# A change to a kernel

A Trainium2 kernel in raw Bass. Each change is traced through the code before it is run; then its result is given, and at the end why.

## The inputs

From the reference program:

~~~python
D_MODEL = 1024
BATCH = 1
SEQ = 1024
DEPTH = 1
DEC_BATCH = 8
DEC_SEQ = 1
PAST_LEN = 4096
PAGE_SIZE = 128
MLA_HEADS = 8
MLA_NOPE = 64
MLA_ROPE = 32
MLA_VDIM = 64
MLA_Q_RANK = 256
MLA_KV_RANK = 128
MLA_SCALE = (MLA_NOPE + MLA_ROPE) ** -0.5
ROPE_THETA = 10000.0
Q_BLOCK = 128
GLA_HEADS = 4
GLA_DK = 64
GLA_DV = 128
GLA_GATE_RANK = 16
GLA_TAU = 16.0
GLA_CHUNK = 64
MLA_WIDTH = MLA_HEADS * MLA_VDIM
GLA_WIDTH = GLA_HEADS * GLA_DV
MIX_WIDTH = MLA_WIDTH + GLA_WIDTH
IN_SPLITS = (MLA_Q_RANK, MLA_KV_RANK, MLA_ROPE, MLA_WIDTH, GLA_HEADS * GLA_DK, GLA_HEADS * GLA_DK, GLA_WIDTH, GLA_GATE_RANK, GLA_WIDTH)
IN_WIDTH = MLA_Q_RANK + MLA_KV_RANK + MLA_ROPE + MLA_WIDTH + 2 * GLA_HEADS * GLA_DK + GLA_WIDTH + GLA_GATE_RANK + GLA_WIDTH
DEEPNORM_ALPHA = (2 * DEPTH) ** 0.25
DEEPNORM_BETA = (8 * DEPTH) ** -0.25
NORM_EPS = 1e-6
kernel_name = "hybrid_mla_gla_deepnorm_adaln_step"
F32 = jnp.float32
~~~

The reference program's inputs, by name, type and shape:

~~~text
x_prompt: float32 [1, 1024, 1024]
x_sample: float32 [8, 1, 1024]
cache_kv_latent: float32 [1, 320, 128, 128]
cache_k_rope: float32 [1, 320, 128, 32]
state_gla: float32 [1, 8, 4, 64, 128]
page_table: int32 [8, 32]
c_prompt: float32 [1, 1024]
c_sample: float32 [8, 1024]
w_ada: float32 [1, 1024, 3072]
b_ada: float32 [1, 3072]
w_in: float32 [1, 1024, 2480]
q_norm_g: float32 [1, 256]
w_uq: float32 [1, 256, 768]
kv_norm_g: float32 [1, 128]
w_uk: float32 [1, 128, 8, 64]
w_uv: float32 [1, 128, 8, 64]
w_gate_up: float32 [1, 16, 256]
b_gate: float32 [1, 256]
gla_norm_g: float32 [1, 4, 128]
w_out: float32 [1, 1024, 1024]
ln_g: float32 [1, 1024]
ln_b: float32 [1, 1024]
~~~

## The kernel

This version passes the check below. Parts that the changes do not touch are left out, as marked.

~~~python
from contextlib import ExitStack
import numpy as np
import concourse.bass as bass
from concourse import mybir
F32 = mybir.dt.float32
F32R = mybir.dt.float32r
I32 = mybir.dt.int32
U8 = mybir.dt.uint8
ALU = mybir.AluOpType
ACT = mybir.ActivationFunctionType
AX_X = mybir.AxisListType.X
P = 128
D = 1024
SEQ = 1024
NB = 8
PAST, PAGE = 4096, 128
H, NOPE, ROPE, VD = 8, 64, 32, 64
QK = NOPE + ROPE
QR, KVR = 256, 128
GH, DK, DV, GR = 4, 64, 128, 16
W_CQ, W_CKV, W_KR, W_GM, W_GQ, W_GK, W_GV, W_GL, W_GG, W_END = (
# ... lines 22 to 24 left out
MLA_SCALE = float(QK) ** -0.5
GLA_SCALE = float(DK) ** -0.5
TAU = 16.0
T = SEQ // P
KT = D // P
CHUNKS = ((0, W_GM), (W_GM, W_GQ), (W_GQ, W_GV), (W_GG, W_END), (W_GV + 256, W_GG), (W_GV, W_GV + 256))
WIDTH = tuple(b - a for a, b in CHUNKS)
NCH = len(CHUNKS)
HALF = SEQ // 2
LEVELS = 7
WIDE = 2
ROWS = 16
SUBS = PAGE // ROWS
# ... lines 38 to 44 stand in the diff
LN_EXP_SET = 6
def shape_constants():
    r = np.arange(P)
    c = {}
    c["ident"] = np.eye(P, dtype=np.float32)
# ... lines 50 to 93 left out
def hybrid_step(nc, a, o):
    with ExitStack() as ctx:
        def sb(name, shape, dt=F32):
            return ctx.enter_context(nc.sbuf_tensor("s_" + name, shape, dt))
# ... lines 98 to 118 left out
        ident = sb("ident", [P, P])
        after = sb("after", [P, P])
# ... lines 121 to 133 left out
        F, F_parts, w_uq = in_turn(("front", [P, 2 * H * QK], F32), ("front_parts", [P, 2 * H * QK], F32R), ("w_uq", [P, 2, H * QK], F32))
# ... lines 135 to 146 left out
        banks = ctx.enter_context(nc.psum_tensor("banks", [P, 8, 512], F32))
        taken = [0]
        def carve(n, *dims, rows=P, at=None, region=None):
            region = C if region is None else region
            start = taken[0] if at is None else at
            taken[0] = start + n
            v = region[0:rows, start:start + n]
            if len(dims) > 1:
                names = "abcd"[:len(dims)]
                v = v.rearrange(f"p ({' '.join(names)}) -> p {' '.join(names)}",
                                **{k: d for k, d in zip(names, dims)})
            return v
# ... lines 159 to 168 left out
        carve(512, region=F)
# ... lines 170 to 222 left out
        S = carve(2 * DV, 2, DV)
# ... lines 224 to 226 left out
        sums_raw = carve((LEVELS + 1) * P, at=taken[0], region=act_flat)
# ... lines 228 to 230 left out
        assert taken[0] <= 4 * SEQ
        LAT, RO = ROWS * KVR, ROWS * ROPE
        def slab(t):
            return z[:, t, W_GV:W_GV + SEQ]
        q_tok = z[:, 1, W_GV:W_GV + H * QK]
        q_rt = z[:, 1, W_GV + H * QK:W_GV + H * (QK + ROPE)]
        Pm = [slab(3), slab(4), slab(0)]
# ... lines 238 to 245 stand in the diff
        qlw = carve(NB * 56, NB, 56)
        qrw = carve(NB * 32, NB, 32)
        o_new = carve(NB * (KVR + 1), NB, KVR + 1, rows=H)
        s_gmT = carve(4 * NB, 4, NB)
        nm = carve(NB * SPLITS, NB, SPLITS)
# ... lines 251 to 258 left out
        assert taken[0] <= MLA_AT + 3 * D, taken[0]
# ... lines 260 to 277 left out
        assert taken[0] <= 2 * LAT
        s_ss = sb("s_ss", [NB, 8])
        w_ukT = carve(H * P, H, P, rows=NOPE)
        assert taken[0] <= MLA_AT
        s_kz = [carve(2 * 256, 2, 256, at=2 * LAT + 512 * i, rows=NB) for i in range(2)]
        zr = z_flat
        taken[0] = 3 * W_END
# ... lines 285 to 292 stand in the diff
        p_s = [carve(P, region=zr) for _ in range(2)]
        pick = carve(2 * (P + 32), 2, P + 32, region=zr)
        assert taken[0] <= FIRST_KEYS[0] * W_END + W_GV
        taken[0] = 4 * W_END
        pTx.append(carve(4 * 4 * 40, 4, 4, 40, region=zr))
        lat.append(carve(LAT, region=zr))
        kro.append(carve(RO, region=zr))
        kroT1 = carve(4 * P, 4, P, region=zr)
        assert taken[0] <= FIRST_KEYS[1] * W_END + W_GV
        taken[0] = FIRST_KEYS[1] * W_END + W_GV + SEQ
        lat.append(carve(LAT, region=zr))
        kro.append(carve(RO, region=zr))
        latT1 = carve(4 * 512, 4, 512, region=zr)
        assert taken[0] <= T * W_END, taken[0]
# ... lines 307 to 315 stand in the diff
        selw = carve(NB * SPLITS * 32, NB, SPLITS, 32, region=zr)
        assert taken[0] <= W_END + W_GV
        taken[0] = W_END + W_GV + SEQ
        wt = carve(NB * SPLITS, NB, SPLITS, region=zr)
        nmin = carve(NB, region=zr)
# ... lines 321 to 324 left out
        o_q = carve(2 * KVR, 2, KVR, region=zr)
        oT_lat = carve(2 * P, 2, P, region=zr)
        assert taken[0] <= 2 * W_END + 680
        pt_i = ctx.enter_context(nc.sbuf_tensor("s_pt", [P, NSTEPS], I32))
        idx = ctx.enter_context(nc.sbuf_tensor("s_idx", [P, NSTEPS], I32))
        idx_half = ctx.enter_context(nc.sbuf_tensor("s_idx_half", [P, 2, NSTEPS], I32))
        z_rf = z_r[:].rearrange("p t n -> p (t n)")
# ... lines 332 to 339 stand in the diff
            [carve(4 * P, 4, P, at=at, region=C_parts), carve(4 * P, 4, P, at=at + 4 * P, region=C_parts)] for at in (LAT + D, D)]
        r_t = carve(D, at=2 * LAT)
        gateP = carve(D, at=2 * LAT + D)
        x_t = carve(D, at=MLA_AT + D)
        y_t = carve(D, at=MLA_AT + 2 * D)
# ... lines 345 to 348 left out
        gateS = zs[:, 0:D]
        g_ln = z_flat[:, LAT3 + LAT:LAT3 + LAT + D]
        b_ln = z_flat[:, 3 * W_END:3 * W_END + D]
        y_samples = z_flat[0:NB, W_GQ:W_GQ + D]
# ... lines 353 to 430 left out
        sc_done = sem("sc_done")
# ... lines 432 to 441 left out
        p_pe = samp("pe_steps")
        PREP = {n: i + 1 for i, n in enumerate((
# ... lines 444 to 447 left out
        f_dm = samp("merge_steps")
        MERGE = {n: i + 1 for i, n in enumerate(("min", "gmin", "d", "selw", "half", "oq", "oT"))}
# ... lines 450 to 452 left out
        p_tabs = samp("tabs")
# ... lines 454 to 466 left out
        f_in = [samp(f"f_in{i}") for i in range(UNITS)]
        f_T = samp("f_T")
        f_Tc = samp("f_Tc")
        f_sc = samp("f_sc")
        f_mx = samp("f_mx")
        f_p = samp("f_p")
        f_pT = samp("f_pT")
        f_pTc = samp("f_pTc")
        f_o = samp("f_o")
        f_oc = samp("f_oc")
# ... lines 477 to 480 left out
        gate_b = sem("gate_b")
# ... lines 482 to 500 left out
        STEPS = [(large, (turns[:v].count("L"),)) if turns[v] == "L" else
# ... lines 502 to 541 left out
        def pieces_before(at):
            return sum(1 for other in PIECES_AT if other < at)
        def projected_before(at):
            return 2 + sum(1 for other in PROJECTED_AT if other < at)
        def turned_before(at):
# ... lines 547 to 552 stand in the diff
            return v.rearrange("p (b two s) -> p b two s", two=2, s=s)
        def keys_then_queries(t, s):
            v = kq[t % 2]
            return bass.AP(v.tensor, v.offset, [v.ap[0], [2 * s, P // s], [256 + s, 2], [1, s]])
# ... lines 557 to 562 left out
        def score_of(s, u):
            return score_bank(s)[:, 512 * u:512 * u + P * (STEPS[s][0] + 1)]
        def weights_of(s, u):
            w = P * (STEPS[s][0] + 1)
# ... lines 567 to 577 left out
        lat_half_rows = a["cache_kv_latent"].rearrange("n (s r) d -> (n s) (r d)", r=ROWS // 2)
# ... lines 579 to 597 left out
        for half in range(2):
# ... lines 599 to 611 left out
        def _(sp):
# ... lines 613 to 634 left out
            sp.dma_start(ada_gate, w_ada[:, :, 2 * D:3 * D]).then_inc(rest_in, 16)
# ... lines 636 to 660 left out
            sp.dma_start(w_uq[:], a["w_uq"].rearrange("(k p) n -> p k n", p=P)).then_inc(uq_in, 16)
            for t in range(T):
                sp.wait_ge(a_copied, 3 * t + 3)
                sp.dma_start(KTh[NOPE:QK, 1:H, P * t:P * t + P],
                             KTh[NOPE:QK, 0:1, P * t:P * t + P].to_broadcast([ROPE, H - 1, P])).then_inc(kr_in, 16)
# ... lines 666 to 669 left out
            with nc.allow_non_contiguous_dma(reason="page numbers"):
                tab = a["page_table"].rearrange("b (c g) -> g (b c)", g=PAGES)
                for g in range(PAGES):
                    sp.dma_start(pt_i[SUBS * g:SUBS * g + SUBS, :], tab[g:g + 1, :].to_broadcast([SUBS, NSTEPS])).then_inc(p_pt, 16)
            sp.wait_ge(p_out, 32)
            sp.wait_ge(S_out, 32)
            sp.dma_start(o_new[:, :, 0:KVR], o["kv_sample"][:, :, 0, :].to_broadcast([H, NB, KVR])).then_inc(p_rows, 16)
            sp.wait_ge(p_pe, PREP["qT"])
# ... lines 678 to 685 left out
            for k in range(KT):
                sp.wait_ge(sc_done, steps_of(T - 1)[k] + 1)
                sp.dma_start(w_out[:, k, :], w_out_rows[:, k, :]).then_inc(w_out_in, 16)
            sp.wait_ge(mixed, N_PAIRS_OF_HEADS)
            sp.dma_start(pick, a["c_pick"]).then_inc(p_tabs, 16)
            sp.wait_ge(f_o, NSTEPS)
            sp.wait_ge(gate_b, 2)
            sp.dma_start(g_ln, a["ln_g"].to_broadcast([P, D])).then_inc(ln_in, 16)
            sp.dma_start(b_ln, a["ln_b"].to_broadcast([P, D])).then_inc(ln_in, 16)
# ... lines 695 to 713 left out
        def _(pool):
# ... lines 715 to 737 left out
                decay_parts(t)
            pool.wait_ge(kv_out, 32)
            pool.wait_ge(a_copied, 3 * T)
            pool.wait_ge(p_norm, 1)
# ... lines 742 to 751 stand in the diff
            def keys_of(pair):
                if pair < 2:
                    pool.wait_ge(p_pe, PREP["qlat"])
                else:
                    pool.wait_ge(p_pe, PREP["kv0"] + pair - 2)
                nc.gpsimd.tensor_tensor(s_kz[pair % 2], zs[:, W_GK:W_GV].unsqueeze(1).to_broadcast([NB, 2, 256]),
                                        own8[:, 2 * pair:2 * pair + 2].unsqueeze(2).to_broadcast([NB, 2, 256]), ALU.mult).then_inc(p_kz, 1)
            for n, i in enumerate(BLOCKS):
                pool.wait_ge(qp_copied, 2 * n + 2)
                q3 = q_tok.rearrange("p (h e) -> p h e", h=H)[:, :, NOPE:QK]
# ... lines 762 to 770 left out
                if n == 0:
# ... lines 772 to 775 left out
                    nc.gpsimd.memset(nm[:, :, HALVES], -NEG).then_inc(p_padded, 1)
# ... lines 777 to 792 left out
            pool.wait_ge(sc_done, LAST_GROUP)
            gather(2)
            pool.wait_ge(p_pe, PREP["o1"])
            pool.wait_ge(p_out, 64)
            gather(0)
            pool.wait_ge(p_pe, PREP["T3"])
            gather(1)
# ... lines 800 to 814 stand in the diff
        @block.scalar
        def _(act):
            act.dma_start(CONSTS[0][0], CONSTS[0][1]).then_inc(ident_in, 16)
            for dst, src in EARLY:
# ... lines 819 to 867 left out
            def latent_norms():
                act.wait_ge(proj_copied, T)
                act.wait_ge(padded, 3)
                for t in range(T):
# ... lines 872 to 875 left out
                    nc.scalar.activation(sq_junk[:, 0:KVR], z[:, t, W_CKV:W_KR], ACT.Square, accum_out=ss[:, 1, t:t + 1]).then_inc(chain_a, 1)
# ... lines 877 to 880 left out
                nc.scalar.activation(sq_junk[0:NB, 0:KVR], zs[:, W_CKV:W_KR], ACT.Square, accum_out=s_ss[:, 1:2]).then_inc(chain_a, 1)
                act.add_instruction(mybir.InstLoadActFuncSet(name=nc.get_next_instruction_name(), act_func_set_id=LN_EXP_SET,
                                                             ins=[], outs=[]))
                nc.scalar.activation(lnss[:, 0, :], ss[:, 0, :], ACT.Ln, bias=eps_t[:], scale=1.0 / QR).then_inc(chain_a, 1)
                nc.scalar.activation(lnss[:, 1, :], ss[:, 1, :], ACT.Ln, bias=eps_t[:], scale=1.0 / KVR).then_inc(chain_a, 1)
                act.wait_ge(chain_a, 2 * T + 2)
                nc.scalar.activation(s_ss[:, 2:3], s_ss[:, 0:1], ACT.Ln, bias=eps_t[0:NB], scale=1.0 / QR).then_inc(chain_a, 1)
                nc.scalar.activation(s_ss[:, 3:4], s_ss[:, 1:2], ACT.Ln, bias=eps_t[0:NB], scale=1.0 / KVR).then_inc(chain_a, 1)
                act.wait_ge(chain_a, 2 * T + 4)
                nc.scalar.activation(rstd, lnss, ACT.Exp, scale=-0.5).then_inc(rstd_ready, 1)
                act.wait_ge(chain_a, 2 * T + 6)
                nc.scalar.activation(s_ss[:, 4:6], s_ss[:, 2:4], ACT.Exp, scale=-0.5).then_inc(p_rstd, 1)
# ... lines 893 to 921 left out
            def latent_out(t):
# ... lines 923 to 928 left out
                nc.scalar.activation(KTh[NOPE:QK, 0, P * t:P * t + P], banks[NOPE:QK, 6, 384:512], ACT.Copy).then_inc(a_copied, 1)
# ... lines 930 to 934 left out
            def latent_values_out(t):
                act.wait_ge(kv_done, t + 1)
                act.wait_ge(kdec_ready, t + 1)
                nc.scalar.activation(z[:, t, W_GQ:W_GV], banks[:, 2, :], ACT.Copy).then_inc(v_copied, 1)
# ... lines 939 to 944 left out
            def soft(t):
                n0 = n_a
                act.wait_ge(zneg_ready, t + 1)
                nc.scalar.activation(zneg, zneg, ACT.Exp).then_inc(chain_a, 1)
                act.wait_ge(chain_a, n0 + 1)
                nc.scalar.activation(zneg, zneg, ACT.Ln, bias=1.0).then_inc(lnz_ready, 1)
                return n0 + 1
            def decay(t, c):
# ... lines 953 to 956 left out
                nc.scalar.activation(es[:, 4 * half:4 * half + 4, hp, :], banks[:, hp, :].rearrange("p (l i) -> p l i", l=4),
                                     ACT.Exp, scale=1.0 / TAU).then_inc(e_ready, 1)
            def decay_rest(t):
                act.wait_ge(cum_done, 5 * t + 5)
                nc.scalar.activation(esuf, banks[:, 7, 0:256], ACT.Exp, scale=1.0 / TAU).then_inc(e_ready, 1)
# ... lines 962 to 969 left out
            def o_stats(t):
# ... lines 971 to 976 left out
                nc.scalar.activation(ss4, ss4, ACT.Ln, bias=eps_t[:], scale=1.0 / DV).then_inc(chain_a, 1)
# ... lines 978 to 980 left out
                nc.scalar.activation(rstd4, ss4, ACT.Exp, scale=-0.5).then_inc(r4_ready, 1)
# ... lines 982 to 987 left out
            def qt_half(n, q):
                act.wait_ge(qt_done, 2 * n + q + 1)
                if n >= len(QTb):
                    act.wait_ge(sc_done, steps_of(BLOCKS[n - len(QTb)])[-1] + 1)
# ... lines 992 to 1039 left out
            def samples_piece(n):
                used = 0
                if n in (PREP["q0"], PREP["q1"]):
                    q = n - PREP["q0"]
                    act.wait_ge(p_pe, n)
                    nc.scalar.activation(sq[:, 384 * q:384 * q + 384], banks[0:NB, 7, 0:384], ACT.Copy, scale=MLA_SCALE).then_inc(p_free, 1)
                if n in (PREP["wT0"], PREP["wT1"]):
                    q = n - PREP["wT0"]
                    act.wait_ge(p_pe, n)
                    nc.scalar.activation(w_ukT[:, 4 * q:4 * q + 4, :], banks[0:NOPE, 7, :].rearrange("p (h r) -> p h r", h=4), ACT.Copy).then_inc(p_free, 1)
                if n in (PREP["o0"], PREP["o1"]):
                    par = n - PREP["o0"]
                    act.wait_ge(p_pe, n)
                    nc.scalar.activation(s_o4[:, par, :], banks[:, 7, 0:256], ACT.Copy).then_inc(p_free, 1)
                if n == PREP["o"]:
                    act.wait_ge(p_pe, n)
                    nc.scalar.activation(s_o, banks[0:NB, 7, :].rearrange("p (t c) -> p t c", t=2), ACT.Copy).then_inc(p_free, 1)
                if n == PREP["wT0"]:
                    act.wait_ge(p_zn, 1)
                    nc.scalar.activation(s_zn, s_zn, ACT.Exp).then_inc(chain_a, 1)
                    act.wait_ge(chain_a, n_a + 1)
                    nc.scalar.activation(s_zn, s_zn, ACT.Ln, bias=1.0).then_inc(p_ln, 1)
                    used = 1
                if n == PREP["qT"]:
                    act.wait_ge(p_la, 1)
                    nc.scalar.activation(s_la, s_la, ACT.Exp).then_inc(p_dec, 1)
                if n == PREP["o"]:
# ... lines 1067 to 1071 left out
                    nc.scalar.activation(s_ss[:, 0:4], s_ss[:, 0:4], ACT.Ln, bias=eps_t[0:NB], scale=1.0 / DV).then_inc(chain_a, 1)
                    act.wait_ge(chain_a, n_a + 5)
                    nc.scalar.activation(s_ss[:, 4:8], s_ss[:, 0:4], ACT.Exp, scale=-0.5).then_inc(p_r4, 1)
# ... lines 1075 to 1095 left out
            def keys_out(n, j):
                act.wait_ge(f_T, turned(n, j))
                if n >= 2:
                    act.wait_ge(f_sc, n - 1)
                if j < 4:
                    nc.scalar.activation(latT(n, j), banks[:, j, :], ACT.Copy).then_inc(f_Tc, 1)
                else:
                    nc.scalar.activation(kroT[n % 2], banks[:, 4, :].rearrange("p (g t) -> p g t", g=4), ACT.Copy).then_inc(f_Tc, 1)
            def weights(n):
                act.wait_ge(f_mx, n + 1)
# ... lines 1106 to 1112 stand in the diff
            def high_mixed(t):
                nc.scalar.activation(m_hi[t % 3], mixT[:, :, P * t:P * t + P], ACT.Copy).then_inc(m_hi_ready, 1)
            for s in range(len(STEPS) + LAG):
                if s == 2:
                    act.wait_ge(gated_T, T)
                    act.wait_ge(S_out, 32)
                for place in (HEAD, TAIL):
                    if place == TAIL:
                        if s == len(STEPS):
                            act.wait_ge(qt_done, 2 * T)
                        if s >= len(STEPS):
                            for j in range(2):
                                keys_out(0, 2 * (s - len(STEPS)) + j)
                        if s >= LAG:
                            transposed_out(s - LAG)
                        if s < len(STEPS):
# ... lines 1129 to 1134 left out
                        qt_half(*TURNED_AT[s, place])
                    if piece_at(s, place):
                        n_a = samples_piece(piece_at(s, place))
            keys_out(0, 4)
# ... lines 1139 to 1166 stand in the diff
            for q in range(2):
# ... lines 1168 to 1174 stand in the diff
            def deviation(n, rows):
                act.wait_ge(y_var, n + 1)
                nc.scalar.activation(lr[0:rows, 0:1], bag[0:rows, 1:2], ACT.Ln, bias=eps_t[0:rows], scale=1.0).then_inc(chain_a, 1)
                act.wait_ge(chain_a, n_a + n + 1)
                nc.scalar.activation(lr[0:rows, 1:2], lr[0:rows, 0:1], ACT.Exp, scale=-0.5).then_inc(y_rstd, 1)
# ... lines 1180 to 1186 left out
        def _(dve):
# ... lines 1188 to 1210 left out
            def modulation_samples(half):
                part, at = slice(4 * half, 4 * half + 4), 4 * half
                nc.vector.tensor_copy(shsT[:, part, :], mt[:, :, 0, 0:NB]).then_inc(chain_d, 1)
                nc.vector.tensor_scalar(scsT[:, part, :], mt[:, :, 1, 0:NB], 1.0, None, ALU.add).then_inc(chain_d, 1)
                dve.wait_ge(chain_d, at + 2)
# ... lines 1216 to 1321 left out
            def scaled(t):
# ... lines 1323 to 1344 left out
                nc.vector.tensor_tensor(kdec[t % 2], esuf, z[:, t, W_GK:W_GV], ALU.mult).then_inc(kdec_ready, 1)
# ... lines 1346 to 1421 left out
            def samples_piece(n):
                used = 0
                if n == PREP["T1"]:
                    dve.wait_ge(p_pe, n)
# ... lines 1426 to 1433 left out
                if n == PREP["gate"]:
                    dve.wait_ge(p_pe, n)
# ... lines 1436 to 1451 left out
                if n == PREP["qT"]:
                    dve.wait_ge(p_pe, n)
# ... lines 1454 to 1459 left out
                if n == PREP["qlat"]:
                    dve.wait_ge(p_pe, n)
                    nc.vector.tensor_copy(qlw[:, :, 24:24 + H], banks[:, 7, 0:64].rearrange("p (h b) -> p b h", h=H)).then_inc(p_free, 1)
                if n == PREP["init"]:
                    dve.wait_ge(p_pe, n)
                    nc.vector.memset(o_new[:, :, KVR:KVR + 1], 1.0)
                    nc.vector.tensor_scalar(nm[0:H, :, HALVES], banks[0:H, 7, 0:NB], -1.0, None, ALU.mult).then_inc(p_free, 1)
                if n == PREP["T2"]:
                    dve.wait_ge(p_pe, n)
# ... lines 1469 to 1473 left out
                if PREP["kv0"] <= n <= PREP["kv3"]:
                    dve.wait_ge(p_pe, n)
                    dve.wait_ge(p_state_in, 32)
                    dve.wait_ge(p_free, PREP["T2"])
                    for b in range(2 * (n - PREP["kv0"]), 2 * (n - PREP["kv0"]) + 2):
                        for hp in range(2):
                            c0 = 256 * (b % 2) + P * hp
# ... lines 1481 to 1486 left out
                if n == PREP["T3"]:
                    dve.wait_ge(p_pe, n)
# ... lines 1489 to 1497 left out
            def largest_scores(s):
                i, heads = STEPS[s]
                c = 2 * (s % 4)
                dve.wait_ge(sc_done, s + 1)
                if i >= PAIRED:
# ... lines 1503 to 1505 left out
                    nc.vector.tensor_reduce(nmx[:, c:c + 1], score_of(s, 0), AX_X, ALU.max, negate=True).then_inc(mx_ready, 1)
                else:
# ... lines 1508 to 1510 left out
                    nc.vector.tensor_reduce(nmx[:, c:c + 2], banks[:, 2 * (s % 2):2 * (s % 2) + 2, 0:P * (i + 1)], AX_X, ALU.max,
                                            negate=True).then_inc(mx_ready, 1)
# ... lines 1513 to 1525 left out
            for s in range(len(STEPS) + 5):
# ... lines 1527 to 1531 left out
                if 0 < s < len(STEPS):
                    n_d = largest_scores(s)
                if 1 <= s <= len(STEPS):
# ... lines 1535 to 1539 left out
                if piece_at(s, TAIL):
                    n_d = samples_piece(piece_at(s, TAIL))
                if s == PIECES_AT[PREP["o"] - 1][0] + 1:
                    samples_gated()
# ... lines 1544 to 1571 stand in the diff
            dve.wait_ge(chain_d, n_d)
            nc.vector.tensor_copy(gbc.rearrange("x (j q) -> x j q", q=H), gmin.unsqueeze(1).to_broadcast([NB, P // H, H])).then_inc(f_dm, 1)
            dve.wait_ge(p_pe, PREP["gT"])
            nc.vector.tensor_copy(nm_all, banks[:, 6, 384:384 + NB]).then_inc(chain_d, 1)
            n_d += 1
            dve.wait_ge(chain_d, n_d)
            nc.vector.tensor_tensor(wt, nm_all.unsqueeze(2).to_broadcast([P, NB, SPLITS]), nm, ALU.subtract).then_inc(f_dm, 1)
            dve.wait_ge(f_w, 1)
            nc.vector.tensor_tensor(selw, wt.unsqueeze(3).to_broadcast([P, NB, SPLITS, 32]),
                                    sel[:].unsqueeze(1).unsqueeze(1).to_broadcast([P, NB, SPLITS, 32]), ALU.mult).then_inc(f_dm, 1)
            dve.wait_ge(p_pe, PREP["sum"])
            for f in range(2):
                nc.vector.reciprocal(rden[:, f:f + 1], banks[:, 6 + f, KVR:KVR + 1]).then_inc(chain_d, 1)
            n_d += 2
            dve.wait_ge(chain_d, n_d)
            for f in range(2):
                nc.vector.tensor_scalar(o_q[:, f, :], banks[:, 6 + f, 0:KVR], rden[:, f:f + 1], None, ALU.mult).then_inc(f_dm, 1)
            dve.wait_ge(p_pe, PREP["oT"])
            nc.vector.tensor_copy(oT_lat, banks[:, 6, 256:512].rearrange("p (f x) -> p f x", f=2)).then_inc(f_dm, 1)
            dve.wait_ge(p_pe, PREP["v"])
# ... lines 1592 to 1600 left out
            for k in range(KT):
                dve.wait_ge(wo_hi, k + 1)
                nc.vector.tensor_tensor(w_out_lo[:, k, :], w_out[:, k, :], w_out_hi[k], ALU.subtract).then_inc(wo_lo, 1)
# ... lines 1604 to 1607 left out
            def added(n, v, cols, gate, product):
# ... lines 1609 to 1616 left out
                for c0 in range(cols.start, cols.stop, 512):
                    q = c0 // 512
                    nc.vector.bn_stats(bst[v, 6 * q:6 * q + 6], r_t[v, c0:c0 + 512]).then_inc(chain_d, 1)
# ... lines 1620 to 1660 left out
        def _(pe):
# ... lines 1662 to 1774 left out
            def latent_rows(t):
# ... lines 1776 to 1781 left out
                nc.tensor.transpose(banks[0:QK, 6, 384:512], z[:, t, W_KR - NOPE:W_GM], ident[:]).then_inc(a_transposed, 1)
# ... lines 1783 to 1791 left out
            def gate_rows(t):
# ... lines 1793 to 1796 left out
                nc.tensor.transpose(banks[0:GR, 7, 256:384], z[:, t, W_GL:W_GG], ident[:]).then_inc(gl_transposed, 1)
# ... lines 1798 to 1828 left out
            def near_products(t, levels):
# ... lines 1830 to 1835 left out
                for n in levels:
                    for hp in range(2):
                        for g in range(4):
                            for par in range(2):
                                rows, c0 = slice(64 * par, 64 * par + 64), P * hp + 32 * g
# ... lines 1841 to 1846 left out
            def far_products(t):
                if t > 0:
                    pe.wait_ge(gated_ready, t)
                for hp in range(2):
                    for par in range(2):
                        rows, c0 = slice(64 * par, 64 * par + 64), P * hp
                        nc.tensor.matmul(banks[0:64, 4 + par, 256 + 64 * hp:320 + 64 * hp], xs[rows, 0, c0:c0 + 64], xs[rows, 0, c0 + 64:c0 + 128],
                                         start=True, stop=True)
                for hp in range(2):
                    for blk in range(2):
                        for par in range(2):
                            rows, c0, at = slice(64 * par, 64 * par + 64), P * hp + 64 * blk, 96 - 32 * blk
# ... lines 1859 to 1910 left out
            def head_scores(s):
# ... lines 1912 to 1921 left out
                last.then_inc(sc_done, 1)
# ... lines 1923 to 2047 left out
            def samples_piece(n):
# ... lines 2049 to 2067 left out
                if n in (PREP["wT0"], PREP["wT1"]):
                    for h in range(4):
                        c0 = NOPE * (4 * (n - PREP["wT0"]) + h)
# ... lines 2071 to 2088 left out
                if PREP["kv0"] <= n <= PREP["kv3"]:
                    pair = n - PREP["kv0"]
                    pe.wait_ge(p_kz, pair + 1)
                    for b in range(2):
                        for h in range(GH):
                            rows = slice(64 * (h % 2), 64 * (h % 2) + 64)
                            c0 = 256 * b + P * (h // 2)
# ... lines 2096 to 2111 left out
                last.then_inc(p_pe, 1)
            def weights_turned(r):
                pe.wait_ge(pn_ready, r + 1)
                for g in range((blocks_of(r) + 3) // 4):
# ... lines 2116 to 2118 left out
                    for b in range(4 * g, min(4 * g + 4, blocks_of(r))):
                        last = nc.tensor.transpose(banks[:, 4 + k0 % 2, P * (b % 4):P * (b % 4) + P], Pm[r % 3][:, P * b:P * b + P], ident[:])
                    last.then_inc(pt_done, 1)
            def bank_of_queries(at):
                if pieces_before(at):
                    pe.wait_ge(p_free, pieces_before(at))
            def piece(at):
                pe.wait_ge(qp_copied, projected_before(at))
# ... lines 2127 to 2133 stand in the diff
                    last = nc.tensor.transpose(banks[:, j, P * r:P * r + P], cached(n, 4 * j + r), ident[:])
                last.then_inc(f_T, 1)
            def rotary_transposed(n):
                if n >= 1:
                    pe.wait_ge(f_Tc, 5 * n)
                for g in range(4):
                    last = nc.tensor.transpose(banks[:, 4, P * g:P * g + P], kro[n % UNITS][:, P * g:P * g + P], ident[:])
                last.then_inc(f_T, 1)
            for s in range(len(STEPS) + LAG):
                if s == 1:
                    pe.wait_ge(S_ready, 2 * T)
                if 0 < s < len(STEPS):
# ... lines 2146 to 2148 left out
                for place in (HEAD, TAIL):
                    if place == TAIL:
# ... lines 2151 to 2156 left out
                        if s >= LAG:
                            r = s - LAG
                            if s == len(STEPS):
# ... lines 2160 to 2167 left out
                    if (s, place) in TURNED_AT:
                        bank_of_queries((s, place))
                        q_transpose(*TURNED_AT[s, place])
                    if piece_at(s, place):
# ... lines 2172 to 2199 stand in the diff
                return nc.tensor.matmul(banks[:, q, :], pick[:, q, 0:P], modB[:], start=True, stop=True)
            def gates_of_samples(q):
                return nc.tensor.matmul(banks[0:32, 2 + q, :], pick[:, q, P:P + 32], modB[:], start=True, stop=True)
            def low_part(t, k):
# ... lines 2204 to 2235 left out
            def all_transposed(n):
                for j in range(4):
                    keys_transposed(n, j)
                rotary_transposed(n)
            for j in range(2):
                keys_transposed(1, j)
            pe.wait_ge(pt_copied, groups(len(STEPS)))
            rotary_transposed(0)
            products(N_PAIRS_OF_HEADS - 1)
            pe.wait_ge(mixed, N_PAIRS_OF_HEADS)
            pe.wait_ge(p_free, PIECES)
            for j in range(2, 4):
# ... lines 2248 to 2279 stand in the diff
                    g = b % 4
                    rows = slice(0, P if c < HALVES else H)
                    values = o_all[:, b, c, :] if c < HALVES else o_new[:, b, :]
                    last = nc.tensor.matmul(banks[32 * g:32 * g + 32, 6 + b // 4, 0:KVR + 1], selw[rows, b, c, :], values,
                                            start=(c == 0), stop=(c == SPLITS - 1))
            last.then_inc(p_pe, 1)
            high_rows(0, 3)
            pe.wait_ge(f_dm, MERGE["oq"])
            for f in range(2):
                last = nc.tensor.transpose(banks[:, 6, 256 + P * f:256 + P * f + P], o_q[:, f, :], ident[:])
            last.then_inc(p_pe, 1)
            high_rows(0, 4)
            pe.wait_ge(f_dm, MERGE["oT"])
# ... lines 2293 to 2296 left out
            last.then_inc(p_pe, 1)
# ... lines 2298 to 2347 left out
~~~

## The check

Each version is built for the chip and then run in the instruction-level simulator with its race detector on. The run must end, and the outputs must be finite and agree with the reference within bounds. A version can fail by a data race, a semaphore race, a deadlock, NaN or inf, wrong values, a read of memory that it has not written, or a refusal by the build. The simulator fills memory that was never written with NaN and refuses most reads of bytes that still belong to an earlier tile. The race detector takes semaphore waits and drains, with what follows from them, as order. Queue order serves between TensorE's matmuls and transposes, except in the row-tile case below; on another engine it does not order a compute instruction's write after an earlier compute instruction's read, whatever the distance. It also counts as data races, when nothing orders them, two engines on one PSUM bank and 32-partition quadrant, reads included; two matmuls from different row tiles of one tiling mode into one bank and quadrant; and two Pool instructions in which different Q7 cores both read or both write the same 16 partitions, the cores being counted from each operand's start partition. A wait on an engine's compute instruction covers its earlier compute instructions. Most reads of SBUF or PSUM bytes last written under another tensor's name are refused, padding included.

## Change 1, to the kernel above

~~~diff
--- before.py
+++ after.py
@@ -38,7 +38,8 @@
 PAGES = P // SUBS
 HALVES = PAST // (P * ROWS)
 NSTEPS = NB * HALVES
-UNITS = 5
+UNITS = 6
+IN_HALVES = (2, 3)
 SPLITS = HALVES + 1
 CN = 8448
 NEG = -1.0e30
@@ -238,8 +239,9 @@
         PTb = [slab(t).rearrange("p (j s) -> p j s", j=T) for t in (5, 6, 7)]
         MLA_AT = 2 * LAT + 2 * RO
         taken[0] = MLA_AT
-        QTb = [z[0:QK, 2, W_GV:W_GV + H * P].rearrange("p (h s) -> p h s", h=H), sb("qt1", [QK, H, P]),
-               carve(H * P, H, P, rows=QK), sb("qt3", [QK, H, P])]
+        qt1, qt3 = sb("qt1", [P, H * P]), sb("qt3", [P, H * P])
+        QTb = [v.rearrange("p (h s) -> p h s", h=H) for v in
+               (z[0:QK, 2, W_GV:W_GV + H * P], qt1[0:QK], carve(H * P, rows=QK), qt3[0:QK])]
         nmx = carve(8)
         rsum = carve(8)
         rinv = carve(8)
@@ -285,8 +287,8 @@
         lat = [carve(LAT, at=LAT * i) for i in range(2)]
         kro = [carve(RO, at=2 * LAT + RO * i) for i in range(2)]
         EARLY_SLABS = (1, 2)
-        lat.append(None)
-        kro.append(w_uq[:].rearrange("p k n -> p (k n)")[:, 0:RO])
+        lat += [None, None]
+        kro += [w_uq[:].rearrange("p k n -> p (k n)")[:, 0:RO], carve(RO, at=MLA_AT)]
         FIRST_KEYS = (3, 5)
         taken[0] = 3 * W_END
         pTx = [carve(4 * 4 * 40, 4, 4, 40, region=zr)]
@@ -307,9 +309,11 @@
         kroT0 = z[:, 0, W_GM:W_GQ].rearrange("p (g s) -> p g s", g=4)
         def latT(n, j):
             return slab(FIRST_KEYS[j // 2])[:, 512 * (j % 2):512 * (j % 2) + 512] if n % 2 == 0 else latT1[:, j, :]
+        def half_of(u, half):
+            return slab(EARLY_SLABS[half]) if u == 2 else (qt1, qt3)[half][:]
         def cached(n, r):
             u, c0 = n % UNITS, KVR * r
-            return slab(EARLY_SLABS[c0 // SEQ])[:, c0 % SEQ:c0 % SEQ + KVR] if u == 2 else lat[u][:, c0:c0 + KVR]
+            return half_of(u, c0 // SEQ)[:, c0 % SEQ:c0 % SEQ + KVR] if u in IN_HALVES else lat[u][:, c0:c0 + KVR]
         kroT = [kroT0, kroT1]
         taken[0] = W_GQ
         o_all = carve(NB * HALVES * (KVR + 1), NB, HALVES, KVR + 1, region=zr)
@@ -332,8 +336,8 @@
         def slab_r(t):
             return z_r[:, t, W_GV:W_GV + SEQ]
         LAT3, LAT4 = 4 * W_END + 640, FIRST_KEYS[1] * W_END + W_GV + SEQ
-        w_out_hi = [slab_r(EARLY_SLABS[0]), slab_r(EARLY_SLABS[1]), slab_r(FIRST_KEYS[0]), slab_r(FIRST_KEYS[1]),
-                    z_rf[:, LAT3:LAT3 + D], z_rf[:, LAT3 + D:LAT3 + LAT], z_rf[:, LAT4:LAT4 + D], z_rf[:, LAT4 + D:LAT4 + LAT]]
+        w_out_hi = [z_rf[:, LAT3:LAT3 + D], z_rf[:, LAT3 + D:LAT3 + LAT], z_rf[:, LAT4:LAT4 + D], z_rf[:, LAT4 + D:LAT4 + LAT],
+                    slab_r(FIRST_KEYS[0]), slab_r(FIRST_KEYS[1]), slab_r(EARLY_SLABS[0]), slab_r(EARLY_SLABS[1])]
         FREE_AT = 2 * W_END + 680
         m_hi = [carve(KT * P, KT, P, at=RO, region=F_parts), carve(KT * P, KT, P, at=LAT, region=C_parts), carve(KT * P, KT, P, at=0, region=C_parts)]
         m_lo = [[carve(4 * P, 4, P, at=FREE_AT, region=z_rf), carve(4 * P, 4, P, at=0, region=F_parts)]] + [
@@ -547,6 +551,8 @@
             return 2 + sum(1 for other in TURNED_AT if other < at)
         def out_bank(t):
             return (4, 0, 2)[t % 3]
+        def scores_of(n):
+            return banks[:, 5, 0:P] if n % 2 == 0 else banks[:, 6, 256:256 + P]
         def gla_out(h):
             return banks[:, 4 + h % 2, P * (h // 2):P * (h // 2) + P]
         def halves_of(v, s):
@@ -742,10 +748,10 @@
             nc.gpsimd.tensor_copy(s_kr4, s_kr.unsqueeze(1).to_broadcast([NB, 4, ROPE])).then_inc(p_norm, 1)
             def gather(n):
                 at = bass.IndirectOffsetOnAxis(ap=idx[:, n:n + 1], axis=0)
-                if n % UNITS == 2:
-                    for half, t in enumerate(EARLY_SLABS):
+                if n % UNITS in IN_HALVES:
+                    for half in range(2):
                         at_half = bass.IndirectOffsetOnAxis(ap=idx_half[:, half, n:n + 1], axis=0)
-                        nc.gpsimd.indirect_dma_start(slab(t), None, lat_half_rows, at_half).then_inc(f_in[2], 16)
+                        nc.gpsimd.indirect_dma_start(half_of(n % UNITS, half), None, lat_half_rows, at_half).then_inc(f_in[n % UNITS], 16)
                 else:
                     nc.gpsimd.indirect_dma_start(lat[n % UNITS], None, lat_rows, at).then_inc(f_in[n % UNITS], 16)
                 nc.gpsimd.indirect_dma_start(kro[n % UNITS], None, kro_rows, at).then_inc(f_in[n % UNITS], 16)
@@ -800,15 +806,16 @@
             pool.wait_ge(mixed, N_PAIRS_OF_HEADS - 3 * H // 2)
             for v in pTx:
                 nc.gpsimd.memset(v, 0.0).then_inc(p_padded, 1)
+            pool.wait_ge(sc_done, len(STEPS))
+            gather(3)
             pool.wait_ge(pv_done, N_PAIRS_OF_HEADS)
-            for n in range(3, UNITS):
+            for n in range(4, UNITS):
                 gather(n)
             for n in range(UNITS, NSTEPS):
                 pool.wait_ge(f_o, n - UNITS + 1)
-                pool.wait_ge(f_mx, n - 3)
                 gather(n)
             pool.wait_ge(m_hi_ready, 1)
-            pool.wait_ge(f_o, 13)
+            pool.wait_ge(f_T, 5 * 15)
             for half in range(2):
                 nc.gpsimd.tensor_tensor(m_lo[0][half], mixT[:, 4 * half:4 * half + 4, 0:P], m_hi[0][:, 4 * half:4 * half + 4, :],
                                         ALU.subtract).then_inc(m_lo_first, 1)
@@ -1106,7 +1113,7 @@
                 if n >= 2:
                     act.wait_ge(f_pT, n - 1)
                 b, c = divmod(n, HALVES)
-                nc.scalar.activation(p_s[n % 2], banks[:, 5, 0:P], ACT.Exp, bias=nm[:, b, c:c + 1],
+                nc.scalar.activation(p_s[n % 2], scores_of(n), ACT.Exp, bias=nm[:, b, c:c + 1],
                                      accum_out=o_all[:, b, c, KVR:KVR + 1]).then_inc(f_p, 1)
             def high_out(k):
                 nc.scalar.activation(w_out_hi[k], w_out[:, k, :], ACT.Copy).then_inc(wo_hi, 1)
@@ -1139,28 +1146,28 @@
             act.wait_ge(mixed, N_PAIRS_OF_HEADS)
             for j in range(5):
                 keys_out(1, j)
-            weights(0)
-            for n in range(NSTEPS):
-                if n + 2 < NSTEPS:
-                    for j in range(5):
-                        keys_out(n + 2, j)
-                if n + 1 < NSTEPS:
-                    weights(n + 1)
-                if n == NSTEPS - 4:
+            for n in range(2):
+                weights(n)
+            for n in range(2, NSTEPS, 2):
+                for j in range(5):
+                    keys_out(n, j)
+                for j in range(5):
+                    keys_out(n + 1, j)
+                weights(n)
+                if n == NSTEPS - 2:
                     high_mixed(0)
-                if n == NSTEPS - 3:
                     act.wait_ge(w_out_in, 16 * KT)
-                    act.wait_ge(f_o, 13)
-                    act.wait_ge(f_sc, 15)
-                    for k in range(4):
-                        high_out(k)
-                if n == NSTEPS - 2:
-                    act.wait_ge(f_o, 14)
-                    high_out(4)
-                    high_out(5)
-                    act.wait_ge(f_o, 15)
-                    high_out(6)
-                    high_out(7)
+                    high_out(0)
+                weights(n + 1)
+            act.wait_ge(f_o, 12)
+            for k in range(1, 4):
+                high_out(k)
+            act.wait_ge(f_sc, 15)
+            high_out(4)
+            high_out(5)
+            act.wait_ge(f_o, 15)
+            high_out(6)
+            high_out(7)
             act.wait_ge(f_dm, MERGE["d"])
             nc.scalar.activation(wt, wt, ACT.Exp).then_inc(f_w, 1)
             act.wait_ge(gate_b, 2)
@@ -1168,7 +1175,6 @@
                 nc.scalar.activation(gateP[:, 512 * q:512 * q + 512], banks[:, q, :], ACT.Copy).then_inc(gate_bc, 1)
                 nc.scalar.activation(gateS[:, 512 * q:512 * q + 512], banks[0:NB, 2 + q, :], ACT.Copy).then_inc(gate_bc, 1)
             high_mixed(1)
-            act.wait_ge(f_o, NSTEPS)
             high_mixed(2)
             act.wait_ge(sproj_done, NCH + 1)
             nc.scalar.activation(y_samples, banks[0:NB, 6:8, :].rearrange("p b n -> p (b n)"), ACT.Copy).then_inc(gate_bc, 1)
@@ -1544,28 +1550,32 @@
             def largest(n):
                 b, c = divmod(n, HALVES)
                 dve.wait_ge(f_sc, n + 1)
-                nc.vector.tensor_reduce(nm[:, b, c:c + 1], banks[:, 5, 0:P], AX_X, ALU.max, negate=True).then_inc(f_mx, 1)
+                nc.vector.tensor_reduce(nm[:, b, c:c + 1], scores_of(n), AX_X, ALU.max, negate=True).then_inc(f_mx, 1)
             def weights_out(n):
                 dve.wait_ge(f_pT, n + 1)
                 if n >= 2:
                     dve.wait_ge(f_o, n - 1)
                 nc.vector.tensor_copy(pTx[n % 2][:, :, :, 0:H],
-                                      banks[:, 6, 0:P].rearrange("p (g r q) -> p g r q", g=4, r=4)).then_inc(f_pTc, 1)
-            def values_out(n):
-                b, c = divmod(n, HALVES)
-                dve.wait_ge(f_o, n + 1)
-                nc.vector.tensor_copy(o_all[:, b, c, 0:KVR], banks[:, 7, 0:KVR]).then_inc(f_oc, 1)
+                                      banks[:, 6, P * (n % 2):P * (n % 2) + P].rearrange("p (g r q) -> p g r q", g=4, r=4)).then_inc(f_pTc, 1)
+            def values_out(b):
+                dve.wait_ge(f_o, HALVES * (b + 1))
+                nc.vector.tensor_copy(o_all[:, b, :, 0:KVR], banks[:, 7, 0:HALVES * KVR].rearrange("p (c x) -> p c x", c=HALVES)).then_inc(f_oc, 1)
             dve.wait_ge(mixed, N_PAIRS_OF_HEADS)
             largest(0)
+            largest(1)
             dve.wait_ge(p_padded, 7)
-            for n in range(NSTEPS):
+            for b in range(NB):
+                n = HALVES * b
                 weights_out(n)
-                if n + 1 < NSTEPS:
-                    largest(n + 1)
-                if n + 1 == NSTEPS:
+                weights_out(n + 1)
+                if b + 1 < NB:
+                    largest(n + 2)
+                else:
                     dve.wait_ge(f_mx, NSTEPS)
                     nc.vector.tensor_reduce(nmin, nm, AX_X, ALU.min).then_inc(f_dm, 1)
-                values_out(n)
+                values_out(b)
+                if b + 1 < NB:
+                    largest(n + 3)
             dve.wait_ge(p_pe, PREP["minT"])
             nc.vector.tensor_reduce(gmin, banks[0:NB, 6, 256:256 + P].rearrange("x (j q) -> x q j", q=H), AX_X, ALU.min).then_inc(chain_d, 1)
             n_d += 1
@@ -2127,7 +2137,7 @@
                 pe.wait_ge(qt_copied, turned_before(at))
                 samples_piece(piece_at(*at))
             def keys_transposed(n, j):
-                pe.wait_ge(f_in[n % UNITS], (48 if n % UNITS == 2 else 32) * (n // UNITS + 1))
+                pe.wait_ge(f_in[n % UNITS], (48 if n % UNITS in IN_HALVES else 32) * (n // UNITS + 1))
                 if n >= 1:
                     pe.wait_ge(f_Tc, 5 * (n - 1) + j + 1)
                 for r in range(4):
@@ -2172,28 +2182,31 @@
                         piece((s, place))
             def scores(n):
                 pe.wait_ge(f_Tc, 5 * n + 5)
-                if n >= 1:
-                    pe.wait_ge(f_p, n)
+                if n >= 2:
+                    pe.wait_ge(f_p, n - 1)
+                    if n % 2 == 1:
+                        pe.wait_ge(f_pTc, n - 1)
                 for r in range(4):
                     for g in range(4):
-                        nc.tensor.matmul(banks[32 * g:32 * g + 32, 5, 0:P], qlw[:, n // HALVES, 24 - H * r:56 - H * r],
+                        nc.tensor.matmul(scores_of(n)[32 * g:32 * g + 32], qlw[:, n // HALVES, 24 - H * r:56 - H * r],
                                          latT(n, g)[:, P * r:P * r + P], start=(r == 0), stop=False)
                 for g in range(4):
-                    last = nc.tensor.matmul(banks[32 * g:32 * g + 32, 5, 0:P], qrw[:, n // HALVES, :], kroT[n % 2][:, g, :], start=False, stop=True)
+                    last = nc.tensor.matmul(scores_of(n)[32 * g:32 * g + 32], qrw[:, n // HALVES, :], kroT[n % 2][:, g, :], start=False, stop=True)
                 last.then_inc(f_sc, 1)
             def weights_transposed(n):
-                pe.wait_ge(f_p, n + 1)
-                if n >= 1:
-                    pe.wait_ge(f_pTc, n)
-                nc.tensor.transpose(banks[:, 6, 0:P], p_s[n % 2], ident[:]).then_inc(f_pT, 1)
+                if n % 2 == 0:
+                    pe.wait_ge(f_p, n + 2)
+                    if n >= 2:
+                        pe.wait_ge(f_pTc, n)
+                nc.tensor.transpose(banks[:, 6, P * (n % 2):P * (n % 2) + P], p_s[n % 2], ident[:]).then_inc(f_pT, 1)
             def weighted(n):
                 pe.wait_ge(f_pTc, n + 1)
-                if n >= 1:
-                    pe.wait_ge(f_oc, n)
+                if n >= HALVES and n % HALVES == 0:
+                    pe.wait_ge(f_oc, n // HALVES)
                 for r in range(4):
                     for g in range(4):
                         window = pTx[n % 2][:, g, :, :].rearrange("p r q -> p (r q)")[:, 32 * r:32 * r + 32]
-                        last = nc.tensor.matmul(banks[32 * g:32 * g + 32, 7, 0:KVR], window,
+                        last = nc.tensor.matmul(banks[32 * g:32 * g + 32, 7, KVR * (n % HALVES):KVR * (n % HALVES) + KVR], window,
                                                 cached(n, 4 * g + r), start=(r == 0), stop=(r == 3))
                 last.then_inc(f_o, 1)
             def gates_of_prompt(q):
@@ -2248,32 +2261,35 @@
                 keys_transposed(1, j)
             rotary_transposed(1)
             scores(0)
-            for n in range(NSTEPS):
-                if n + 2 < NSTEPS:
-                    all_transposed(n + 2)
-                if n == NSTEPS - 2:
-                    pe.wait_ge(p_tabs, 16)
-                    pe.wait_ge(f_Tc, 5 * NSTEPS)
-                    gates_of_prompt(0)
-                if n == NSTEPS - 1:
-                    gates_of_samples(0)
+            scores(1)
+            for n in range(0, NSTEPS - 2, 2):
+                all_transposed(n + 2)
+                all_transposed(n + 3)
                 weights_transposed(n)
-                if n + 1 < NSTEPS:
-                    scores(n + 1)
-                if n == NSTEPS - 2:
-                    gates_of_prompt(1).then_inc(gate_b, 1)
-                if n == NSTEPS - 1:
-                    gates_of_samples(1).then_inc(gate_b, 1)
-                    pe.wait_ge(f_dm, MERGE["min"])
-                    nc.tensor.transpose(banks[0:NB, 6, 256:256 + P], nmin, ident[:]).then_inc(p_pe, 1)
+                weights_transposed(n + 1)
+                scores(n + 2)
                 weighted(n)
+                weighted(n + 1)
+                scores(n + 3)
+            pe.wait_ge(p_tabs, 16)
+            pe.wait_ge(f_Tc, 5 * NSTEPS)
+            gates_of_prompt(0)
+            gates_of_samples(0)
+            gates_of_prompt(1).then_inc(gate_b, 1)
+            weights_transposed(NSTEPS - 2)
+            weights_transposed(NSTEPS - 1)
+            gates_of_samples(1).then_inc(gate_b, 1)
+            pe.wait_ge(f_dm, MERGE["min"])
+            nc.tensor.transpose(banks[0:NB, 6, 256:256 + P], nmin, ident[:]).then_inc(p_pe, 1)
+            weighted(NSTEPS - 2)
+            weighted(NSTEPS - 1)
             high_rows(0, 0)
             pe.wait_ge(f_dm, MERGE["gmin"])
             nc.tensor.transpose(banks[:, 6, 384:384 + NB], gbc, ident[0:NB, 0:NB]).then_inc(p_pe, 1)
             high_rows(0, 1)
             high_rows(0, 2)
             pe.wait_ge(f_dm, MERGE["selw"])
-            pe.wait_ge(f_oc, NSTEPS)
+            pe.wait_ge(f_oc, NB)
             pe.wait_ge(p_rows, 16)
             for c in range(SPLITS):
                 for b in range(NB):
~~~

### Trace

1. The hunks in order:
   - `UNITS` goes from 5 to 6, and `IN_HALVES = (2, 3)` is new.
   - `qt1` and `qt3` become full `[P, H * P]` tensors.
   - `lat` and `kro` gain a unit 3, with `kro[3]` at `MLA_AT`.
   - `half_of` is new, and `cached` is changed.
   - `w_out_hi` is permuted.
   - `scores_of(n)` is bank 5 columns 0:128 for even n, and bank 6 columns 256:384 for odd n.
   - `gather` takes two half units, and Pool's waits on `sc_done`, `f_o`, `f_mx` and `f_T` change.
   - The ACT `weights` reads `scores_of`, and the ACT loop is paired.
   - The DVE `largest`, `weights_out` and `values_out` are paired. Bank 6 holds two transposes, and bank 7 holds `HALVES` outputs.
   - The PE `f_in` count follows `IN_HALVES`.
   - The PE `scores`, `weights_transposed`, `weighted` and main loop are paired, and the last wait becomes `f_oc, NB`.

2. Constants. `HALVES` = 4096/(128·16) = 2, `NSTEPS` = 16, LAT = 2048, RO = 512, `MLA_AT` = 5120. The list `lat` has two C entries, two None, then two `append`s, which makes 6. `kro` has two, `w_uq`, `MLA_AT`, then two, also 6. Units 2 and 3 go through `half_of`, so no None is indexed. The `f_in` count of 48 matches two half gathers plus one `kro` gather.

3. Does unit 3 overwrite live queries? `gather(3)` follows `pool.wait_ge(sc_done, len(STEPS))`, so every `head_scores` read of `QTb` is over. `kro[3]` spans C columns 5120:5632, inside `QTb[2]` (5120:6144). The gathers write all 128 partitions of `qt1` and `qt3` before `cached` reads them, under the same names. Closed. `gateP` also starts at 2·2048+1024 = 5120. It is written after `gate_b` reaches 2, and both gate matmuls follow `pe.wait_ge(f_Tc, 5 * NSTEPS)`, so the last use of `kro[3]` (n = 15) is past.

4. Is the removed `f_mx` wait missed in the gathers? `gather(6)` waits `f_o` ≥ 1, so `weighted(0)` is finished. The transposes of unit 0 come earlier on the PE queue, and the Trainium skill's TensorE page states that matmuls start and complete in program order. `gather(15)` waits `f_o` ≥ 10, which covers n = 9. Closed.

5. `w_out_hi` reuse. `high_out(0)` writes the bytes of `lat[4]`, last used at n = 10. It follows `weights(14)`, hence `f_sc` 15, and `scores(14)` is queued after `weighted(11)`. `high_out(1..3)` wait `f_o` 12, which covers n = 11 for unit 5. Slabs 3 and 5 wait `f_sc` 15, past the last even `latT`. The early slabs wait `f_o` 15, past n = 14. Pool waits `f_T` 75, that is, all transposes through n = 14, so `w_uq` is free for `m_lo[0]`. Closed on the printed lines.

6. Does the paired schedule deadlock? First trip: PE issues `scores(0)` and `scores(1)`, DVE runs `largest(0)` and `largest(1)`, ACT runs `weights(0)` and `weights(1)`, giving `f_p` = 2. ACT `keys_out(2, j)` needs `f_sc` 1 and `keys_out(3, j)` needs `f_sc` 2, both met. PE `weights_transposed(0)` needs `f_p` 2, met. `scores(2)` needs `f_p` 1 and `f_Tc` 15. `weighted(0)` needs `f_pTc` 1, `weighted(1)` needs 2, and `scores(3)` needs `f_p` 2 and `f_pTc` 2. DVE: `weights_out(0)`, `weights_out(1)`, `largest(2)` on `f_sc` 3, `values_out(0)` on `f_o` 2, `largest(3)` on `f_sc` 4. Every producer precedes its consumer.
   Middle trip, n = 6: `weighted(6)` waits `f_oc` 3, produced by `values_out(2)` after `f_o` 6, met on the previous trip.
   Last trip: `weights_transposed(14)` needs `f_p` 16. ACT reaches `weights(15)` after `high_mixed(0)`, the `w_out_in` wait and `high_out(0)`, none of which needs that transpose. `f_o` 15 comes after it. No cycle appears.

7. Bank 7. `weighted(n)` and `weighted(n+1)` write columns 0:128 and 128:256. DVE reads them only after `f_o` ≥ 2(b+1), both done, and the next pair waits `f_oc` ≥ b+1. `start=(r == 0)` of the second clears only bits, and the first group is already complete, so its values remain. Closed.

8. Bank 6, odd scores. `scores(3)` writes columns 256:384 after `f_pTc` ≥ 2, so `weights_out(1)` has finished reading. Between readers, ACT's exponent of step 3 waits `f_mx` ≥ 4, so DVE's `largest(3)` is over. `weights_transposed(2)` waits `f_p` ≥ 4, so ACT has finished with bank 6, and `f_pTc` ≥ 2. These closings hold for the even transpose.

9. Bank 6, the odd transpose. In the new function the waits sit under `if n % 2 == 0:`, so `weights_transposed(1)` has none. It writes `banks[:, 6, 128:256]` straight after `weights_transposed(0)` wrote `banks[:, 6, 0:128]` and incremented `f_pT` to 1. DVE's `weights_out(0)` starts on `dve.wait_ge(f_pT, n + 1)`, that is, `f_pT` ≥ 1, and reads bank 6 columns 0:128 over all partitions.
   Does anything order that read against the second transpose? DVE's wait covers only the first transpose. PE has no wait between the two. For n ≥ 2 the additional DVE wait is `f_o` ≥ n−1, which concerns `weighted(n-2)`, earlier on the PE queue. The `p_padded` wait is unrelated.
   With n = 0 the values are 1 against 1: DVE may read while PE writes. The same pair recurs at n = 2, 6 and 14. Disjoint columns do not help: the Trainium skill's PSUM page says TensorE writing and VectorE reading one bank and quadrant collide even at different addresses.

10. In the old code, one transpose per step was followed by `scores(n + 1)` in bank 5, and the next transpose waited `f_pTc`, so DVE's read never stood beside a bank 6 write. The pairing put the second write behind the signal that releases the reader.

11. Remaining tail: `nmin` goes to bank 6 columns 256:384 after `f_dm` "min", which DVE issues after `weights_out(15)`. That wait covers DVE's earlier instructions. Closed. Who used bank 6 before `scores(1)` is partly in omitted lines.

12. Weighing. The spaces, gathers, weight slabs, bank 7 and the wait graph trace clean. The fault is step 9: `weights_out(n)` for even n reads PSUM bank 6 while the unguarded `weights_transposed(n + 1)` writes the same bank and quadrants. It is unordered on every schedule and is first met at n = 0. A data race on a PSUM bank is the forecast.

Verdict before the run: it fails with a data race (chance of passing: 4 in 100).

### Result

The version failed with a data race.

~~~text
PsumBankConflict: PSUM bank conflict (core 0): DVE READ(banks) and the earlier PE WRITE(banks) both use PSUM bank 6, partitions 0-31, and nothing orders them: the earlier instruction is PE instruction #3553 and engine DVE is only synchronized with PE instructions through #3552.
Prior Instruction I-7850 :  PE Matmult out=[dt.float32@banks_set+3200:[[4096, 128], [1, 128]]] in=[dt.float32@s_ident_set:[[128, 128], [1, 128]], dt.float32@s_z_set+8208:[[19840, 128], [1, 128]]] start_tensor_calc=True stop_tensor_calc=True is_transpose=True tile_size=(128, 128) tile_position=(0, 0)  update:S[samp_f_pT]++1
Current Instruction I-3154 : DVE TensorCopy wait:S[samp_f_pT]>=1 out=[dt.float32@s_z_set+7440:[[19840, 128], [40, 16], [1, 8]]] in=[dt.float32@banks_set+3072:[[4096, 128], [1, 128]]]  update:S[samp_f_pTc]++1
~~~

## Trying a fix

Step 9 found this fault. The message's DVE TensorCopy is `weights_out(0)`, released by `f_pT` ≥ 1, which covers PE through #3552; PE #3553 is `weights_transposed(1)`, writing bank 6 at offset 3200 (column 128). Every even `weights_out` must wait for both transposes of its pair.

~~~diff
--- before.py
+++ after.py
@@ -1553,5 +1553,5 @@
                 nc.vector.tensor_reduce(nm[:, b, c:c + 1], scores_of(n), AX_X, ALU.max, negate=True).then_inc(f_mx, 1)
             def weights_out(n):
-                dve.wait_ge(f_pT, n + 1)
+                dve.wait_ge(f_pT, n + 2 - n % 2)
                 if n >= 2:
                     dve.wait_ge(f_o, n - 1)
~~~

The wait becomes 2 for n = 0 and 1, and 16 for n = 14 and 15, so each copy follows both writes. The odd transpose has no wait of its own, so no cycle arises; the next increment of `f_pT` follows `f_pTc` ≥ n, which the copies supply. Odd scores also wait for both copies. The remaining risk is a hidden fault in the reused bytes or in bank 6's users in left-out lines before `scores(1)`. Chance of passing: 84 in 100.

The patched version passed the check.

The run confirms that ordering each even copy after both transposes passes the check; the patched version was not run on a chip. This cures the fault and gives up only the overlap of the even copy with the odd transpose. In place of this patch, not beside it, a `pe.wait_ge(f_pTc, n)` before odd transposes would also serve, untested. Beside it, the even copy and the odd transpose would wait for each other. "Odd scores also wait for both copies" fails for `scores(1)`: that wait stands under `if n >= 2:`.

## Why change 1 failed

The rule is that two engines may not use one PSUM bank and 32-partition quadrant at once, even in disjoint columns. The check and the Trainium skill's PSUM page both say so. Before the change, `pe.wait_ge(f_pTc, n)` held each later transpose until the previous copy was over.

On a chip (not run), the PSUM page says overlapping accesses raise `PSUM_COLLISION`, and colliding reads mostly return wrong data.

The trace in hindsight. The forecast was right, and step 9 decided it. No second fault showed. Recounted and agreeing: 16 steps, 6 units, 5120 for both `kro[3]` and `gateP`, `f_T` 75, and `f_oc` 3 for `weighted(6)`. Step 11 marks its own gap: earlier users of bank 6 are partly in left-out lines. The patched version, which differs from the failing one only in DVE's wait, settles for the simulator the doubts closed in steps 3 to 8 and 11.

To carry over. When several TensorE writes go into one PSUM bank and quadrant that another engine reads, check that each read is ordered against each write, by semaphore waits and drains or what follows from them. Disjoint columns do not separate engines within a bank and quadrant.
